# A change to a kernel

A Trainium2 kernel in raw Bass. Each change is traced through the code before it is run; then its result is given, and at the end why.

## The inputs

From the reference program:

~~~python
D_MODEL = 1024
BATCH = 1
SEQ = 1024
DEPTH = 1
CHUNK = 64
N_META = 16
Q_BLOCK = 128
NEG_INF = -1e30
RMS_EPS = 1e-6
ROPE_BASE = 10000.0
MLA_HEADS = 8
MLA_Q_LORA = 256
MLA_KV_LORA = 128
MLA_NOPE = 64
MLA_ROPE = 32
MLA_V = 64
DSA_HEADS = 8
DSA_HEAD_DIM = 64
IDX_HEADS = 8
IDX_DIM = 64
K_SEL_MAX = 256
REL_BUCKETS = 32
REL_MAX_DIST = 128
N_GROUPS = 4
EXPERTS_PER_GROUP = 8
N_EXPERTS = N_GROUPS * EXPERTS_PER_GROUP
TOP_K_EXPERTS = 2
D_EXPERT = 256
MOE_BLOCK = 128
IN_SPLITS = (
    MLA_Q_LORA,
    MLA_KV_LORA,
    MLA_ROPE,
    DSA_HEADS * DSA_HEAD_DIM,
    DSA_HEADS * DSA_HEAD_DIM,
    DSA_HEADS * DSA_HEAD_DIM,
    IDX_HEADS * IDX_DIM,
    IDX_DIM,
    IDX_HEADS,
    D_MODEL,
    D_MODEL,
)
IN_COLS = (MLA_Q_LORA + MLA_KV_LORA + MLA_ROPE + 3 * DSA_HEADS * DSA_HEAD_DIM
           + IDX_HEADS * IDX_DIM + IDX_DIM + IDX_HEADS + 2 * D_MODEL)
kernel_name = "hybrid_mla_dsa_hmoe_chunk_causal"
_drawn_inputs = setup_inputs
def setup_inputs(seed: int = 0) -> dict:
    key = jax.random.key(seed)
    ks = jax.random.split(key, 24)
    f32 = jnp.float32
    nrm = lambda k, shape, fan: jax.random.normal(k, shape, f32) * (fan ** -0.5)
    gain = lambda k, shape: 1.0 + 0.05 * jax.random.normal(k, shape, f32)
    H_A_OUT = MLA_HEADS * MLA_V
    H_B_OUT = DSA_HEADS * DSA_HEAD_DIM
    return {
        "x": jax.random.normal(ks[0], (BATCH, SEQ, D_MODEL), f32),
        "meta_tokens": jax.random.normal(ks[1], (N_META, D_MODEL), f32),
        "norm_mix_g": gain(ks[2], (DEPTH, D_MODEL)),
        "w_in": nrm(ks[3], (DEPTH, D_MODEL, IN_COLS), D_MODEL),
        "mla_cq_norm_g": gain(ks[4], (DEPTH, MLA_Q_LORA)),
        "mla_ckv_norm_g": gain(ks[5], (DEPTH, MLA_KV_LORA)),
        "w_mla_uq": nrm(ks[6], (DEPTH, MLA_Q_LORA, MLA_HEADS * (MLA_NOPE + MLA_ROPE)), MLA_Q_LORA),
        "w_mla_ukv": nrm(ks[7], (DEPTH, MLA_KV_LORA, MLA_HEADS * (MLA_NOPE + MLA_V)), MLA_KV_LORA),
        "w_branch_a": nrm(ks[8], (DEPTH, H_A_OUT, D_MODEL), H_A_OUT),
        "w_branch_b": nrm(ks[9], (DEPTH, H_B_OUT, D_MODEL), H_B_OUT),
        "w_out": nrm(ks[10], (DEPTH, D_MODEL, D_MODEL), D_MODEL),
        "rel_bias": 0.5 * jax.random.normal(ks[11], (REL_BUCKETS, DSA_HEADS), f32),
        "norm_ffn_g": gain(ks[12], (DEPTH, D_MODEL)),
        "w_router_group": nrm(ks[13], (DEPTH, D_MODEL, N_GROUPS), D_MODEL),
        "b_router_group": 0.01 * jax.random.normal(ks[14], (DEPTH, N_GROUPS), f32),
        "w_router_expert": nrm(ks[15], (DEPTH, D_MODEL, N_EXPERTS), D_MODEL),
        "b_router_expert": 0.01 * jax.random.normal(ks[16], (DEPTH, N_EXPERTS), f32),
        "w_exp_gate": nrm(ks[17], (DEPTH, N_EXPERTS, D_MODEL, D_EXPERT), D_MODEL),
        "w_exp_up": nrm(ks[18], (DEPTH, N_EXPERTS, D_MODEL, D_EXPERT), D_MODEL),
        "w_exp_down": nrm(ks[19], (DEPTH, N_EXPERTS, D_EXPERT, D_MODEL), D_EXPERT),
        "norm_final_g": gain(ks[20], (D_MODEL,)),
    }
def setup_inputs(seed=0):
    import zlib
    import numpy as np
    out = dict(_drawn_inputs(seed))
    spreads = {}
    factors = {'mla_cq_norm_g': 3.721,
     'mla_ckv_norm_g': 3.914,
     'b_router_group': 13.826,
     'b_router_expert': 13.754,
     'rel_bias': 3.605}
    for name, (base, spread) in spreads.items():
        noise = np.random.default_rng([zlib.crc32(name.encode()), seed]).standard_normal(out[name].shape)
        drawn = base * np.exp(spread * noise) if base else spread * noise
        out[name] = __import__('jax').numpy.asarray(drawn.astype(out[name].dtype))
    for name, factor in factors.items():
        out[name] = (out[name] * factor).astype(out[name].dtype)
    return out
~~~

## The kernel

This version passes the check below. Parts that the changes do not touch are left out, as marked.

~~~python
from contextlib import ExitStack
import numpy as np
import concourse.bass as bass
from concourse import mybir
ALU = mybir.AluOpType
ACT = mybir.ActivationFunctionType
AX = mybir.AxisListType
F32 = mybir.dt.float32
F32R = mybir.dt.float32r
BF16 = mybir.dt.bfloat16
I32 = mybir.dt.int32
P = 128
D = 1024
T = 1024
META = 16
L = META + T
KT = D // P
# ... lines 18 to 20 left out
QL, KVL, ROPE, NOPE, VD = 256, 128, 32, 64, 64
H = 8
# ... lines 23 to 26 left out
BUCKETS, MAXD = 32, 128
# ... lines 28 to 32 left out
REL = L + P
# ... lines 34 to 37 left out
def constants():
# ... lines 39 to 50 left out
    for at, table in ((K_COS, np.cos(ang)), (K_SIN, np.sin(ang))):
# ... lines 52 to 61 left out
    hot = np.zeros((BUCKETS, REL), np.float32)
    hot[bucket, np.arange(REL)] = 1.0
    return c, hot
def hybrid_layer(nc, a, out):
    ctx = ExitStack()
    with ctx:
        base = (nc.sbuf_base if isinstance(nc.sbuf_base, int) else nc.sbuf_base()) + 31 & ~31
        def at(name, shape, dt, off):
            return nc.alloc_sbuf_tensor_at(name, shape, dt, offset=base + off)
        in_use = []
        def sem(name):
            in_use.append(nc.alloc_semaphore(name=name))
            return in_use[-1]
        def recycle():
            with nc.Block() as blk:
                @blk.gpsimd
                def _(pool):
# ... lines 79 to 88 left out
        def dram(name, shape, dt):
            return nc.dram_tensor(name, shape, dt, kind="Internal").ap()
        ps = ctx.enter_context(nc.psum_tensor("ps", [P, 8, 512], F32))
# ... lines 92 to 97 stand in the diff
        xn2_d = dram("xn2_d", (T, D), F32)
        ys_d = dram("ys_d", (2 * T, D), F32)
# ... lines 100 to 106 left out
        R_H, R_Q, R_K, R_V = 12288, 12288 + 33280, 12288 + 33280 + 32768, 12288 + 2 * 33280 + 32768
        R_M = R_V + 18432
        R_S = R_M + 9472
        R_W = R_S + 18944
        R_X = R_W + 33280
# ... lines 112 to 144 left out
        KTa = at("KTa", [P, H, L], F32, R_K)
        Va = at("Va", [P, 9, H * VD], F32, R_V)
# ... lines 147 to 153 left out
        hot = at("hot", [BUCKETS, REL], F32, R_S + 12288)
        rb32 = at("rb32", [BUCKETS, H], F32, R_S + 16960)
        wiT = at("wiT", [P, L], F32, R_M)
        relf = at("relf", [H, REL], F32, R_M + 4160)
# ... lines 158 to 165 left out
        g_raw, g_rest, g_lead = ([at(f"g_{nm}{k}", [P, KT, 256], dt, R_W + 16384 * k + off) for k in range(2)]
                                 for nm, dt, off in (("raw", F32, 0), ("rest", F32R, 0), ("lead", F32R, 8192)))
        eqm = at("eqm", [P, L], F32, R_I)
        cum = at("cum", [P, L], F32, R_I + 4160)
        one = at("one", [P, L], F32, R_I + 8320)
        lr_raw, lr_rest = (at(nm, [P, KT, LR], dt, R_I + 12480) for nm, dt in (("lr_raw", F32), ("lr_rest", F32R)))
        lr_lead = at("lr_lead", [P, KT, LR], F32R, R_I + 12480 + 13312)
        cqT = at("cqT", [P, 2, T], F32, R_X)
        ckvT = at("ckvT", [P, L], F32, R_X + 8192)
        krT = at("krT", [P, L], F32, R_X + 12352)
        lrn = [at(f"lrn{k}", [P, LR], F32, R_X + 16512 + 1664 * k) for k in range(2)]
        rtmp = at("rtmp", [P, 4, H, 16], F32, R_OT)
# ... lines 178 to 184 stand in the diff
        KH = [at(f"KH{k}", [P, L], F32R, R_H + 16640 + 4160 * k) for k in range(2)]
        KL = [at(f"KL{k}", [P, L], F32R, R_H + 16640 + 8320 + 4160 * k) for k in range(2)]
# ... lines 187 to 195 left out
        scale_a = float((NOPE + ROPE) ** -0.5)
# ... lines 197 to 218 left out
        item_of = {item: q for q, item in enumerate(items)}
# ... lines 220 to 225 left out
        def chunks(w):
            edge = 0 if w <= 512 else w // 2 if w <= 1024 else (w - 512) // 2
            cuts = [0] + list(range(edge, w, 512)) * (edge > 0) + [w]
# ... lines 229 to 238 stand in the diff
            sem, ["s_kww", "s_kwh", "s_kwl", "s_wh", "s_wl", "s_lrw", "s_lrh", "s_lrl"])
        s_ij, s_ie, s_il, s_wp, s_wi, s_lg, s_re, s_sc = map(
            sem, ["s_ij", "s_ie", "s_il", "s_wp", "s_wi", "s_lg", "s_re", "s_sc"])
        s_gj, s_ge, s_tk, s_fl, s_uw = map(sem, ["s_gj", "s_ge", "s_tk", "s_fl", "s_uw"])
        s_gds = [sem(f"s_gd{k}") for k in range(4)]
        s_lsq, s_lv, s_lrs, s_lsc, s_lc, s_ln, s_kz = map(
            sem, ["s_lsq", "s_lv", "s_lrs", "s_lsc", "s_lc", "s_ln", "s_kz"])
        s_qp, s_qn, s_qc, s_qt, s_qea, s_qed, s_kv, s_kva, s_kvd, s_h0, s_h1 = map(
            sem, ["s_qp", "s_qn", "s_qc", "s_qt", "s_qea", "s_qed", "s_kv", "s_kva", "s_kvd", "s_h0", "s_h1"])
# ... lines 248 to 250 left out
        def search(dve, done, k, turns):
            per = nsel + 4
            with dve.Fori(0, turns) as it:
                dve.wait_ge(done, it * per + k)
                for i in range(first, NB):
                    count(dve, i, candf[:, i:i + 1], ALU.is_ge).then_inc(done, 1)
                dve.wait_ge(done, it * per + (k + nsel))
                dve.tensor_scalar(rej[:, first:NB], cnt[:, first:NB], KSEL - 0.5, bitf[:, 0:1],
                                  ALU.is_lt, ALU.mult).then_inc(done, 1)
                dve.wait_ge(done, it * per + (k + nsel + 1))
                dve.tensor_scalar(bitf[:, :], bitf[:, :], 0.5, None, ALU.mult).then_inc(done, 1)
                dve.wait_ge(done, it * per + (k + nsel + 2))
                dve.tensor_copy(biti[:, :], bitf[:, :]).then_inc(done, 1)
                dve.wait_ge(done, it * per + (k + nsel + 3))
                dve.scalar_tensor_tensor(cand[:, first:NB], cand[:, first:NB], biti[:, 0:1],
                                         rej[:, first:NB], ALU.bitwise_xor,
                                         ALU.bitwise_xor).then_inc(done, 1)
            k += turns * per
            dve.wait_ge(done, k)
            return k
        with block() as blk:
            @blk.sync
            def _(sp):
                def rows_in(b):
                    if b >= 4:
                        sp.wait_ge(s_xn, b - 3)
                    src = a["x"][0, P * b:P * (b + 1), :] if b < NB else a["meta_tokens"]
                    sp.dma_start(xb[b % 4][0:rows[b], :], src).then_inc(s_xs[b % 4], 16)
# ... lines 279 to 293 stand in the diff
                    rows_in(b)
                with nc.allow_non_contiguous_dma("index key weights, 288 bytes a row"):
                    sp.dma_start(kw_raw[:, :, :], w_in[:, :, C_KI:C_KI + 72]).then_inc(s_kww, 16)
                sp.dma_start(gcq[:, :], a["mla_cq_norm_g"][0].rearrange("(k p) -> p k", p=P),
# ... lines 298 to 305 stand in the diff
                for n, (kind, p, t, (lo, hi)) in enumerate(jobs):
                    if n == EARLY:
# ... lines 308 to 313 left out
                    elif kind == "q":
                        dst, src = qb_d[2 * (p - 12) + t, :, lo - META:hi - META], src[:, 0:hi - lo]
                    elif kind == "k":
# ... lines 317 to 320 left out
                    if n == last_job[p]:
                        if p + 2 < NP:
                            piece_in(p + 2)
# ... lines 324 to 331 stand in the diff
                    r = rows[b]
                    pe.wait_ge(s_xn, b + 1)
                    for half in range(2):
                        n = 2 * b + half
                        if n >= 4:
                            pe.wait_ge(s_hl, n - 3)
                        for k in range(4):
                            c = P * (4 * half + k)
                            mm = pe.transpose(ps[:, n % 4, P * k:P * k + r], xn[b % 2][0:r, c:c + P],
                                              ident[0:r, 0:r])
                        mm.then_inc(s_tr, 1)
                def three(dst, x, y, k):
# ... lines 344 to 350 stand in the diff
                    if n >= 4:
                        pe.wait_ge(s_il, 2 * (n - 3))
                    if kind == "q":
                        pe.wait_ge(s_wl, p + 1)
                        rows_out, (lo, hi) = P, halves[part]
                        wl, wr_, c = g_lead[p], g_rest[p], slice(P * t, P * (t + 1))
                    else:
                        pe.wait_ge(s_kwl, 1)
                        rows_out, (lo, hi) = 72, thirds[part]
                        wl, wr_, c = kw_lead, kw_rest, slice(0, 72)
                    pe.wait_ge(s_hl, 18 if kind == "k" else 8 * (part + 1))
# ... lines 362 to 368 stand in the diff
                    if 0 in ks:
                        if n == first_job[p]:
                            pe.wait_ge(s_wl, p + 1)
# ... lines 372 to 377 left out
                    w_lead, w_rest = (w[p % 2] for w in (g_lead, g_rest))
# ... lines 379 to 387 left out
                def latents(q, b):
                    r, own = rows[b], slice(cols[b], cols[b] + rows[b])
                    pe.wait_ge(s_lrl, 1)
                    pe.wait_ge(s_ge, q - 7)
                    for k in range(KT):
# ... lines 393 to 395 left out
                def latent_rows(q, b):
                    r, bank = rows[b], item_bank(q)
                    pe.wait_ge(s_ge, q - 7)
                    pe.wait_ge(s_ln, b + 1)
# ... lines 400 to 420 stand in the diff
                    mm = pe.transpose(ps[:, 7, H * b:H * (b + 1)], wiT[64:72, cols[b]:cols[b] + P],
                                      ident[64:72, 64:72])
                mm.then_inc(s_wp, 1)
                for n, (i, h) in enumerate(steps):
# ... lines 425 to 427 left out
                    for part, keys in enumerate((KiHi, KiLo)):
                        for lo, hi in chunks(WID[i])[1]:
                            mm = pe.matmul(flat[:, o + lo:o + hi], Qi2[:, h, P * i:P * (i + 1)],
# ... lines 431 to 436 left out
                for q in range(EARLY, NI):
                    kind, n = items[q]
                    if kind == "job":
                        job(q, n, range(KT))
                    elif kind == "lr":
# ... lines 442 to 444 left out
                def q_transposes(b):
# ... lines 446 to 449 left out
                    for h in range(H):
                        mm = pe.transpose(ps[0:QKD, 2 * (b % 2) + h // 4, P * (h % 4):P * (h % 4 + 1)],
# ... lines 452 to 458 stand in the diff
                    o = (4 + 2 * (b % 2)) * 512
                    for c, n in ((0, 512), (512, 256)):
                        for k in range(2):
                            mm = pe.matmul(flat[:, o + c:o + c + n], cqT[:, k, P * b:P * (b + 1)],
                                           wuq[:, k, c:c + n], start=(k == 0), stop=(k == 1))
                    mm.then_inc(s_qp, 1)
# ... lines 465 to 485 stand in the diff
                dve.wait_ge(s_qt, b + 1)
# ... lines 487 to 503 stand in the diff
                    act.wait_ge(s_gws[p % 2], 16 * (p // 2 + 1))
                    if p >= 2:
                        act.wait_ge(s_wl, p - 1)
                    act.copy(g_lead[p % 2][:, :, :], g_raw[p % 2][:, :, :]).then_inc(s_wh, 1)
                def rows_lead(b):
                    r = rows[b]
                    for half in range(2):
                        n = 2 * b + half
                        act.wait_ge(s_tr, n + 1)
                        src = ps[:, n % 4, :].rearrange("p (k n) -> p k n", k=4)[:, :, 0:r]
                        act.copy(hHi[:, 4 * half:4 * half + 4, cols[b]:cols[b] + r], src).then_inc(s_hh, 1)
                def idx_out(n):
                    kind, p, t, part = idx_jobs[n]
                    act.wait_ge(s_ij, n + 1)
                    bank = ps[:, 4 + n % 4, :]
                    if kind == "q":
                        for u in range(2):
                            act.copy(Qi2[64 * u:64 * (u + 1), 4 * p + 2 * t + u, 512 * part:512 * (part + 1)],
                                     bank[64 * u:64 * (u + 1), :]).then_inc(s_ie, 1)
                    else:
                        lo, hi = thirds[part]
                        act.copy(wiT[64:72, lo:hi], bank[64:72, 0:hi - lo]).then_inc(s_wp, 1)
                        for u in range(2):
                            act.copy(KiHi[64 * u:64 * (u + 1), lo:hi], bank[0:64, 0:hi - lo]).then_inc(s_ie, 1)
                def job_out(q, n):
# ... lines 529 to 537 left out
                    elif kind == "k":
                        act.copy(dst, src).then_inc(s_ge, 1)
                    else:
                        act.copy(stage[n % 4][0:hi - lo, 0:256], ps[0:hi - lo, item_bank(q), 0:256]).then_inc(s_ge, 1)
                    if n == first_job[p] + 1 and 3 <= p < NP - 1:
                        lead(p + 1)
                def latents_out(q, b):
                    r = rows[b]
                    bank = ps[0:r, item_bank(q), :]
# ... lines 547 to 549 left out
                    act.copy(lrn[b % 2][0:r, :], bank[:, 0:LR]).then_inc(s_lsq, 1)
# ... lines 551 to 555 left out
                    else:
                        act.copy(ss[0:r, 2 * b:2 * b + 1], con[0:r, 0:1]).then_inc(s_lsq, 1)
# ... lines 558 to 562 left out
                def latent_rows_out(q, b):
                    r, bank = rows[b], ps[:, item_bank(q), :]
                    act.wait_ge(s_gj, q + 1)
                    if b < NB:
                        for k in range(2):
                            act.activation(cqT[:, k, P * b:P * (b + 1)], bank[:, P * k:P * (k + 1)], ACT.Copy,
                                           scale=gcq[:, k:k + 1]).then_inc(s_lc, 1)
                    act.activation(ckvT[:, cols[b]:cols[b] + r], bank[:, 256:256 + r], ACT.Copy,
                                   scale=gckv[:, 0:1]).then_inc(s_lc, 1)
                    act.copy(krT[NOPE:QKD, cols[b]:cols[b] + r], bank[NOPE:QKD, 384:384 + r]).then_inc(s_ge, 1)
                for b in range(9):
                    act.wait_ge(s_xs[b % 4], 16 * (b // 4 + 1))
                    if b:
# ... lines 576 to 605 stand in the diff
                act.wait_ge(s_sc, NSTEP)
                for q in range(EARLY, NI):
                    kind, n = items[q]
                    if kind == "job":
                        job_out(q, n)
                        if n == EARLY + 1:
                            act.wait_ge(s_lrw, 16)
                            act.copy(lr_lead[:, :, :], lr_raw[:, :, :]).then_inc(s_lrh, 1)
                    elif kind == "lr":
# ... lines 615 to 618 left out
                for k in range(2):
                    act.copy(KH[k][NOPE:QKD, :], krT[NOPE:QKD, :]).then_inc(s_h0, 1)
                for b in range(NB):
                    act.wait_ge(s_qt, b + 1)
                    src = ps[0:QKD, 2 * (b % 2), :].rearrange("p (h n) -> p h n", h=4)
                    act.mul(QTa[0:QKD, 0:4, P * b:P * (b + 1)], src, scale_a).then_inc(s_qea, 1)
# ... lines 625 to 638 stand in the diff
                def rest(p):
                    pool.wait_ge(s_wh, p + 1)
                    pool.tensor_tensor(g_rest[p % 2][:, :, :], g_raw[p % 2][:, :, :],
                                       g_lead[p % 2][:, :, :].bitcast(F32), ALU.subtract).then_inc(s_wl, 1)
# ... lines 643 to 677 left out
                pool.memset(nhalf[:, :], -0.5).then_inc(s_nh, 1)
                for k in range(2):
                    link(pool.memset(krx[k][:, 0:NOPE], 0.0))
                pool.wait_ge(s_nh, 1)
                for b in range(9):
                    r = rows[b]
                    pool.wait_ge(s_sq, b + 1)
                    pool.tensor_scalar(var[0:r, b:b + 1], ss[0:r, b:b + 1], 1.0 / D, EPS,
                                       ALU.mult, ALU.add).then_inc(s_var, 1)
# ... lines 687 to 701 stand in the diff
                at_job = {b: jobs[LATE + b][1] for b in range(9)}
                p = 5
                for b in range(9):
                    while p < NP and p <= at_job[b] + 1:
                        rest(p)
                        p += 1
                    latents_norm(b)
                while p < NP:
                    rest(p)
                    p += 1
            @blk.vector
            def _(dve):
                def rows_rest(b):
                    r = rows[b]
                    for half in range(2):
                        n = 2 * b + half
                        dve.wait_ge(s_hh, n + 1)
                        src = ps[:, n % 4, :].rearrange("p (k n) -> p k n", k=4)[:, :, 0:r]
# ... lines 720 to 725 stand in the diff
                    if b >= 2:
                        dve.wait_ge(s_tr, 2 * (b - 1))
# ... lines 728 to 735 stand in the diff
                dve.tensor_copy(dmaskb[:, :], con[:, K_DM:K_DM + 64]).then_inc(s_cb, 1)
                dve.tensor_copy(upperb[:, :], con[:, K_U:K_U + P]).then_inc(s_cb, 1)
                dve.memset(onesb[:, :], 1.0).then_inc(s_cb, 1)
                for n, (kind, p, t, part) in enumerate(idx_jobs):
                    bank = ps[:, 4 + n % 4, :]
                    dve.wait_ge(s_ie, 2 * (n + 1))
                    if kind == "q":
                        for u in range(2):
                            c, j = slice(512 * part, 512 * (part + 1)), 4 * p + 2 * t + u
                            lead = Qi2[64 * u:64 * (u + 1), j, c].bitcast(F32)
                            dve.tensor_tensor(Qi2[64 * (1 - u):64 * (2 - u), j, c],
                                              bank[64 * u:64 * (u + 1), :], lead, ALU.subtract).then_inc(s_il, 1)
                    else:
                        lo, hi = thirds[part]
# ... lines 750 to 755 stand in the diff
                dve.wait_ge(s_wi, 1)
# ... lines 757 to 762 stand in the diff
                        dve.tensor_scalar(dst, rt[n % 4][:, 0:WID[i]], w, None, ALU.mult).then_inc(s_sc, 1)
                    else:
# ... lines 765 to 768 left out
                for i in range(NB):
                    dve.memset(score[0:64, OFF[i + 1] - 64:OFF[i + 1]], NEG).then_inc(s_sc, 1)
# ... lines 771 to 777 stand in the diff
                dve.wait_ge(s_tk, k)
                dve.tensor_scalar(rej[:, first:NB], cnt[:, first:NB], KSEL - 0.5, -1.0, ALU.is_lt,
# ... lines 780 to 831 left out
                for k in range(2):
                    dve.tensor_tensor(KL[k][NOPE:QKD, :], krT[NOPE:QKD, :], KH[k][NOPE:QKD, :].bitcast(F32),
                                      ALU.subtract).then_inc(s_h1, 1)
                for b in range(NB):
# ... lines 836 to 839 left out
                    q = flat[:, o:o + H * QKD].rearrange("p (h c) -> p h c", h=H)
                    link(dve.tensor_copy(qtok[b % 2][:, :, 0:NOPE], q[:, :, 0:NOPE]))
                    c = cosv[:, b, :].unsqueeze(1).to_broadcast([P, H, 16])
                    s = sinv[:, b, :].unsqueeze(1).to_broadcast([P, H, 16])
# ... lines 844 to 848 left out
                    if b >= 1:
                        q_out(dve, b - 1)
# ... lines 851 to 863 stand in the diff
        VS = [at(f"VS{k}", [P, 9, 2 * VD], F32R, R_W + 16384 + 7168 + 4608 * k) for k in range(2)]
        px_lo = [at(f"px{i}", [P, P * (i + 2)], F32, R_W + 16384 + 512 * ((0, 2, 5, 9)[i])) for i in range(4)]
        px_hi = [[at(f"px{nm}{i}", [P, P * (i + 2)], F32, home + 512 * (0, 6, 13, 21)[i - 4]) for i in range(4, NB)]
                 for nm, home in (("a", R_S), ("b", R_H))]
# ... lines 868 to 871 left out
        otmp = [at(f"otmp{k}", [P, 4, VD], F32, R_S + 16384 + 1024 * k) for k in range(2)]
        OaT = at("OaT", [P, 4, T], F32, R_W)
        ObT = at("ObT", [P, 4, T], F32, R_S)
        KR = [at(f"KR{k}", [P, L], F32, R_K + 4160 * k) for k in range(2)]
# ... lines 876 to 881 left out
        def load_branch_weights(sp, piece, done):
            for br, name in enumerate(("w_branch_a", "w_branch_b")):
                sp.dma_start(wbr[piece % 2][:, br, :, :], a[name][0].rearrange("(k p) c -> p k c", p=P)
                             [:, :, 256 * piece:256 * (piece + 1)]).then_inc(done, 16)
        s_qr, s_kr, s_vd, s_tb = ([sem(f"s_{nm}{k}") for k in range(2)] for nm in ("qr", "kr", "vd", "tb"))
        s_wb = sem("s_wb")
# ... lines 888 to 929 left out
        (s_qk, s_mx, s_ml, s_ex, s_t, s_ld, s_rs, s_pv, s_ot, s_qa, s_rc, s_om, s_oe, s_z, s_vz, s_hl, s_hr, s_vl,
         s_vr) = map(sem, ["s_qk", "s_mx", "s_ml", "s_ex", "s_t", "s_ld", "s_rs", "s_pv", "s_ot", "s_qa", "s_rc",
                           "s_om", "s_oe", "s_z", "s_vz", "s_hs", "s_hr", "s_vl", "s_vr"])
        with block() as blk:
            @blk.sync
            def _(sp):
                for h in range(H):
# ... lines 937 to 956 left out
                    sp.dma_start(VR[k][0:META, 8, :], vb_d[T:L, c]).then_inc(s_vd[k], 16)
# ... lines 958 to 962 left out
            def _(pe):
                def qk(g):
# ... lines 965 to 977 left out
                    _, parts = chunks(w)
# ... lines 979 to 998 left out
                def turn(k):
# ... lines 1000 to 1015 left out
                    bank = bank_of(k)
# ... lines 1017 to 1046 left out
            def _(act):
# ... lines 1048 to 1060 left out
                for k in range(len(turns)):
                    kind, s, t = turns[k]
                    if kind == "p":
# ... lines 1064 to 1067 left out
                        act.copy(pH[n % RING][:, lo:512], bank_of(k)[:, lo:512]).then_inc(s_ld, 1)
                    elif kind == "o":
                        act.wait_ge(s_t, k + 1)
                        to, j = (ObT, s // 4 - 4) if sparse(s) else (OaT, s // 4)
                        act.copy(to[:, j, 512 * (s % 2):512 * (s % 2 + 1)], bank_of(k)).then_inc(s_oe, 1)
                    for before in pv_after[k]:
                        done = turns[before][1]
# ... lines 1075 to 1077 left out
                        if done >= 2:
                            act.wait_ge(s_t, turn_of[("q", done - 2, 0)] + 1)
                        act.copy(oT[done % 2][:, :], ps[:, 7, :]).then_inc(s_ot, 1)
# ... lines 1081 to 1083 left out
            def _(dve):
# ... lines 1085 to 1116 left out
                for k in range(len(turns)):
                    kind, s, t = turns[k]
                    if kind == "p":
# ... lines 1120 to 1127 left out
                        dve.tensor_tensor(pL[n % RING][:, lo:512], bank_of(k)[:, lo:512],
                                          pH[n % RING][:, lo:512].bitcast(F32), ALU.subtract).then_inc(s_rs, 1)
# ... lines 1130 to 1138 left out
            def _(pool):
# ... lines 1140 to 1150 left out
                def values(hh):
# ... lines 1152 to 1159 left out
                    pool.tensor_copy(to[:, 0:8, 0:VD], raw[:, 0:8, :]).then_inc(s_vl, 1)
                    pool.tensor_copy(to[0:META, 8, 0:VD], raw[0:META, 8, :]).then_inc(s_vl, 1)
                    pool.wait_ge(s_vl, 2 * (hh + 1))
                    pool.tensor_tensor(to[:, 0:8, VD:2 * VD], raw[:, 0:8, :], to[:, 0:8, 0:VD].bitcast(F32),
                                       ALU.subtract).then_inc(s_vr, 1)
                    pool.tensor_tensor(to[0:META, 8, VD:2 * VD], raw[0:META, 8, :], to[0:META, 8, 0:VD].bitcast(F32),
                                       ALU.subtract).then_inc(s_vr, 1)
                def queries(hh):
                    k = hh % 2
                    if hh < H:
                        pool.tensor_copy(q_lead[k][0:QKD, :], QTa[0:QKD, hh, :]).then_inc(s_hl, 1)
                        pool.wait_ge(s_hl, 2 * hh - 1)
                        pool.tensor_tensor(q_rest[k][0:QKD, :], QTa[0:QKD, hh, :], q_lead[k][0:QKD, :].bitcast(F32),
                                           ALU.subtract).then_inc(s_hr, 1)
                    else:
                        pool.wait_ge(s_qr[k], 32 * ((hh - H) // 2 + 1))
                        pool.tensor_copy(QS[k][:, :], QR[k][:, :]).then_inc(s_hl, 1)
                        pool.wait_ge(s_hl, 2 * hh - 1)
                        pool.tensor_tensor(QS[k][64:128, :], QR[k][64:128, :], QS[k][64:128, :].bitcast(F32),
                                           ALU.subtract).then_inc(s_hr, 1)
                        pool.wait_ge(s_hr, 2 * hh - 1)
                def keys(hh):
# ... lines 1182 to 1187 left out
                    pool.tensor_copy(KH[k][0:rows_k, :], raw).then_inc(s_hl, 1)
                    pool.wait_ge(s_hl, 2 * hh)
                    pool.tensor_tensor(KL[k][0:rows_k, :], raw, KH[k][0:rows_k, :].bitcast(F32),
                                       ALU.subtract).then_inc(s_hr, 1)
# ... lines 1192 to 1209 left out
        with block() as blk:
            @blk.gpsimd
            def _(pool):
# ... lines 1213 to 1218 left out
        s_ow, s_ol = sem("s_ow"), sem("s_ol")
        def wo_leading(act, n):
            half, lo, hi = wo_part[n]
            act.copy(wo_lead[n][:, :, :], wo[half][:, :, lo:hi]).then_inc(s_ow, 1)
        def wo_remainder(dve, n):
            half, lo, hi = wo_part[n]
            dve.wait_ge(s_ow, n + 1)
            dve.tensor_tensor(wo_rest[half][:, :, lo:hi], wo[half][:, :, lo:hi],
                              wo_lead[n][:, :, :].bitcast(F32), ALU.subtract).then_inc(s_ol, 1)
# ... lines 1228 to 1242 left out
        s_yh, s_yl = sem("s_yh"), sem("s_yl")
        x2 = [at(f"x2{k}", [P, D], F32, R_W + 4096 * k) for k in range(2)]
        x2T = [at(f"x2T{k}", [P, KT, P], F32, R_W + 8192 + 4096 * k) for k in range(2)]
        s_wo, s_gt, s_bp, s_y1, s_y2, s_y3, s_bw, s_bh, s_bl, s_oh, s_ol2 = map(
            sem, ["s_wo", "s_gt", "s_bp", "s_y1", "s_y2", "s_y3", "s_bw", "s_bh", "s_bl", "s_oh", "s_ol2"])
        s_gts = [s_gt, sem("s_gt1")]
        s_gf, s_wr, s_xr, s_op, s_h1, s_s2, s_v2, s_r2, s_x2, s_xo, s_t2, s_t2a, s_t2d, s_rp, s_rl, s_rb = map(
            sem, ["s_gf", "s_wr", "s_xr", "s_op", "s_h1", "s_s2", "s_v2", "s_r2", "s_x2", "s_xo", "s_t2",
                  "s_t2a", "s_t2d", "s_rp", "s_rl", "s_rb"])
        s_xrs, s_xos = [s_xr, sem("s_xr1")], [s_xo, sem("s_xo1")]
        JOBS = 16
        with block() as blk:
            @blk.sync
            def _(sp):
                for n in range(JOBS):
# ... lines 1258 to 1263 left out
                    if n == 1:
# ... lines 1265 to 1272 left out
                        sp.dma_start(rbias[:, 0:4], a["b_router_group"].to_broadcast([P, 4])).then_inc(s_rb, 16)
# ... lines 1274 to 1291 left out
            def _(pe):
# ... lines 1293 to 1356 left out
            def _(act):
# ... lines 1358 to 1364 left out
                def rows_lead(br, part, k):
                    c = slice(512 * part, 512 * (part + 1))
                    act.copy(o_lead[br][:, k:k + 2, c], (OaT, ObT)[br][:, k:k + 2, c]).then_inc(s_oh, 1)
# ... lines 1368 to 1404 left out
            def _(dve):
# ... lines 1406 to 1481 left out
            def _(pool):
# ... lines 1483 to 1517 left out
def moe_tables(nc, at, sem, block, ps, con, rl, upperb, onesb, R_H, wts):
# ... lines 1519 to 1543 left out
    both = t("r_both", NB, NE, dt=BF16)
# ... lines 1545 to 1558 left out
    tokf, hi, emp, tok2 = (t(f"r_tok{k}", NBLK) for k in range(4))
# ... lines 1560 to 1571 left out
    with block() as blk:
        @blk.sync
        def _(sp):
# ... lines 1575 to 1578 left out
        def _(act):
# ... lines 1580 to 1584 left out
        def _(pe):
# ... lines 1586 to 1601 left out
        def _(dve):
# ... lines 1603 to 1742 left out
def experts(nc, a, at, sem, block, ps, flat, con, h1, nhalf, tabs, xn2_d, ys_d, out, R_H, R_K, ss, var, rstd,
# ... lines 1744 to 1754 left out
    wk = [at(f"wk{k}", [P, 1], F32, R_H + 896 + 32 * k) for k in range(2)]
# ... lines 1756 to 1762 left out
    S = {n: sem(n) for n in names}
    G = [sem(f"m_g{u}") for u in range(U)]
    ST = [S["m_st"], sem("m_st1")]
    with block() as blk:
        @blk.sync
        def _(sp):
# ... lines 1769 to 1783 left out
        def _(pool):
# ... lines 1785 to 1863 left out
        def _(pe):
# ... lines 1865 to 1882 left out
        def _(act):
            def lead(n, turn_n, u, part, first):
                if part == 0:
                    act.wait_ge(WG[u], turn_n * 32 + 32)
                if not first:
                    act.wait_ge(S["m_gp"], n * 4 + (part - 3))
                act.copy(w_lead[part][:, :, :, :], wgu[u][:, :, 2 * part:2 * part + 2, :]).then_inc(S["m_wl"], 1)
# ... lines 1890 to 1932 left out
        def _(dve):
            def rest(n, u, part):
                dve.wait_ge(S["m_wl"], n * 4 + (part + 1))
                dve.tensor_tensor(w_rest[u][:, :, 2 * part:2 * part + 2, :], wgu[u][:, :, 2 * part:2 * part + 2, :],
                                  w_lead[part][:, :, :, :].bitcast(F32), ALU.subtract).then_inc(S["m_wr"], 1)
# ... lines 1938 to 2008 left out
def overflow(nc, a, at, sem, block, ps, ident, xs, ye, xsT, sg, hm, hmT, tk, dk, wk, wts,
# ... lines 2010 to 2014 left out
    S = {n: sem(n) for n in names}
# ... lines 2016 to 2019 left out
    with block() as blk:
        @blk.sync
        def _(sp):
# ... lines 2023 to 2029 left out
        def _(pool):
# ... lines 2031 to 2050 left out
        def _(pe):
# ... lines 2052 to 2077 left out
        def _(act):
# ... lines 2079 to 2083 left out
        def _(dve):
# ... lines 2085 to 2101 left out
def final(nc, a, at, sem, block, h1, nhalf, ys_d, out, R_K, R_H, ss, var, rstd):
# ... lines 2103 to 2107 left out
    s_g, s_a1, s_a2, s_sq, s_v, s_r, s_o = map(sem, ["f_g", "f_a1", "f_a2", "f_sq", "f_v", "f_r", "f_o"])
    s_ls = [sem(f"f_l{b}") for b in range(NB)]
    s_sts = [sem(f"f_st{k}") for k in range(4)]
    with block() as blk:
        @blk.sync
        def _(sp):
# ... lines 2114 to 2121 left out
        def _(act):
# ... lines 2123 to 2132 left out
        def _(pool):
# ... lines 2134 to 2139 left out
        def _(dve):
# ... lines 2141 to 2159 left out
def kernel(**inputs):
# ... lines 2161 to 2163 left out
    con, hot = constants()
# ... lines 2165 to 2172 left out
~~~

## The check

Each version is built for the chip and then run in the instruction-level simulator with its race detector on. The run must end, and the outputs must be finite and agree with the reference within bounds. A version can fail by a data race, a semaphore race, a deadlock, NaN or inf, wrong values, a read of memory that it has not written, or a refusal by the build. The simulator fills memory that was never written with NaN and refuses most reads of bytes that still belong to an earlier tile. The race detector takes semaphore waits and drains, with what follows from them, as order. Queue order serves between TensorE's matmuls and transposes, except in the row-tile case below; on another engine it does not order a compute instruction's write after an earlier compute instruction's read, whatever the distance. It also counts as data races, when nothing orders them, two engines on one PSUM bank and 32-partition quadrant, reads included; two matmuls from different row tiles of one tiling mode into one bank and quadrant; and two Pool instructions in which different Q7 cores both read or both write the same 16 partitions, the cores being counted from each operand's start partition. A wait on an engine's compute instruction covers its earlier compute instructions. Most reads of SBUF or PSUM bytes last written under another tensor's name are refused, padding included.

## Change 1, to the kernel above

~~~diff
--- before.py
+++ after.py
@@ -92,6 +92,7 @@
         flat = ps[:, :, :].rearrange("p b n -> p (b n)")
         gates_d = dram("gates_d", (2 * KT, P, T), F32)
         rel_d = dram("rel_d", (H, P, REL), F32)
+        rel_s = dram("rel_s", (H, REL), F32)
         qb_d = dram("qb_d", (4, P, T), F32)
         kb_d = dram("kb_d", (4, P, L), F32)
         vb_d = dram("vb_d", (L, H * HD), F32)
@@ -178,7 +179,7 @@
         lrj = at("lrj", [P, QL], F32, R_OT + 2048)
         krx = [at(f"krx{k}", [P, 96], F32, R_OT + 3072 + 384 * k) for k in range(2)]
         wuq = at("wuq", [P, 2, H * QKD], F32, R_W)
-        wukv = at("wukv", [P, H * 128], F32, R_W + 6144)
+        wuk, wuv = (at(nm, [P, H * 64], F32, R_W + 6144 + off) for nm, off in (("wuk", 0), ("wuv", 2048)))
         qtok = [at(f"qtok{k}", [P, H, QKD], F32, R_W + 10240 + 3072 * k) for k in range(2)]
         q_lead = [at(f"q_lead{k}", [P, T], F32R, R_H + 4096 * k) for k in range(2)]
         q_rest = [at(f"q_rest{k}", [P, T], F32R, R_H + 8192 + 4096 * k) for k in range(2)]
@@ -229,10 +230,10 @@
             return (512 - edge) % 512, list(zip(cuts, cuts[1:]))
         def step_at(n):
             return (1024 * (n % 3) if n < WIDE else 1536 * (n % 2)) + chunks(WID[steps[n][0]])[0]
-        kv_jobs = [("k", h, n) for h in range(H) for n in range(3)] + [("v", t, 0) for t in range(9)]
+        kv_jobs = [("k", h, n) for h in range(0, H, 2) for n in range(3)] + [("v", t, 0) for t in range(9)]
         (s_con, s_gain, s_gb, s_sq, s_nh, s_var, s_rstd, s_xn, s_tr, s_hh, s_hl, s_cb, s_rel, s_relp, s_relc,
-         s_reld) = map(sem, ["s_con", "s_gain", "s_gb", "s_sq", "s_nh", "s_var", "s_rstd", "s_xn", "s_tr", "s_hh",
-                             "s_hl", "s_cb", "s_rel", "s_relp", "s_relc", "s_reld"])
+         s_rels, s_reld) = map(sem, ["s_con", "s_gain", "s_gb", "s_sq", "s_nh", "s_var", "s_rstd", "s_xn", "s_tr", "s_hh",
+                             "s_hl", "s_cb", "s_rel", "s_relp", "s_relc", "s_rels", "s_reld"])
         s_xs = [sem(f"s_x{k}") for k in range(4)]
         s_gws = [sem(f"s_gw{k}") for k in range(2)]
         s_kww, s_kwh, s_kwl, s_wh, s_wl, s_lrw, s_lrh, s_lrl = map(
@@ -279,15 +280,15 @@
                 def piece_in(p):
                     c = piece_col[p]
                     sp.dma_start(g_raw[p % 2][:, :, :], w_in[:, :, c:c + 256]).then_inc(s_gws[p % 2], 16)
+                sp.dma_start(rb32[:, :], a["rel_bias"]).then_inc(s_rel, 16)
+                sp.dma_start(hot[:, :], a["hot"]).then_inc(s_rel, 16)
                 rows_in(0)
                 sp.dma_start(gmixb[:, :], a["norm_mix_g"].to_broadcast([P, D])).then_inc(s_gb, 16)
                 sp.dma_start(con[:, :], a["const"]).then_inc(s_con, 16)
                 rows_in(1)
                 rows_in(2)
+                rows_in(3)
                 piece_in(0)
-                rows_in(3)
-                sp.dma_start(rb32[:, :], a["rel_bias"]).then_inc(s_rel, 16)
-                sp.dma_start(hot[:, :], a["hot"]).then_inc(s_rel, 16)
                 rows_in(4)
                 piece_in(1)
                 for b in range(5, 9):
@@ -298,8 +299,6 @@
                              allow_slow_non_contiguous=True).then_inc(s_gain, 16)
                 sp.dma_start(gckv[:, :], a["mla_ckv_norm_g"][0].rearrange("(k p) -> p k", p=P),
                              allow_slow_non_contiguous=True).then_inc(s_gain, 16)
-                sp.wait_ge(s_relc, 1)
-                sp.dma_start(rel_d, relf[:, :].unsqueeze(1).to_broadcast([H, P, REL])).then_inc(s_reld, 16)
                 for p in range(2):
                     sp.wait_ge(s_ij, 6 + 2 * p)
                     piece_in(p + 2)
@@ -324,8 +323,10 @@
                         elif p == NP - 2:
                             sp.dma_start(wuq[:, :, :], a["w_mla_uq"][0].rearrange("(k p) c -> p k c", p=P)
                                          ).then_inc(s_uw, 16)
-                            sp.dma_start(wukv[:, :], a["w_mla_ukv"][0]).then_inc(s_uw, 16)
-                sp.wait_ge(s_reld, 16)
+                            ukv = a["w_mla_ukv"][0].rearrange("c (h n) -> c h n", h=H)
+                            for k, w in enumerate((wuk, wuv)):
+                                sp.dma_start(w[:, :].rearrange("p (h n) -> p h n", h=H),
+                                             ukv[:, :, 64 * k:64 * (k + 1)]).then_inc(s_uw, 16)
             @blk.tensor
             def _(pe):
                 def transposes(b):
@@ -344,7 +345,7 @@
                     pe.matmul(dst, x[0], y[0], start=(k == 0), stop=False)
                     pe.matmul(dst, x[0], y[1], start=False, stop=False)
                     return pe.matmul(dst, x[1], y[0], start=False, stop=(k == KT - 1))
-                def idx_job(n):
+                def idx_job(n, rows_between):
                     kind, p, t, part = idx_jobs[n]
                     if n < 3:
                         pe.wait_ge(s_relc, 1)
@@ -362,7 +363,10 @@
                     for k in range(KT):
                         mm = three(ps[0:rows_out, 4 + n % 4, 0:hi - lo], (wl[:, k, c], wr_[:, k, c]),
                                    (hHi[:, k, lo:hi], hLo[:, k, lo:hi]), k)
-                    mm.then_inc(s_ij, 1)
+                        if k == KT - 1:
+                            mm.then_inc(s_ij, 1)
+                        if k in rows_between:
+                            transposes(rows_between[k])
                 def job(q, n, ks):
                     kind, p, t, (lo, hi) = jobs[n]
                     bank = item_bank(q)
@@ -400,21 +404,16 @@
                     for k in range(0 if b < NB else 2, 3):
                         pe.transpose(ps[:, bank, P * k:P * k + r], lrn[b % 2][0:r, P * k:P * (k + 1)], ident[0:r, 0:r])
                     pe.transpose(ps[0:96, bank, 384:384 + r], krx[b % 2][0:r, :], ident[0:r, 0:r]).then_inc(s_gj, 1)
+                pe.wait_ge(s_rel, 32)
+                for c in range(0, REL, 512):
+                    n = min(512, REL - c)
+                    pe.matmul(flat[0:H, 4 * 512 + c:4 * 512 + c + n], rb32[:, :], hot[:, c:c + n],
+                              start=True, stop=True).then_inc(s_relp, 1)
                 pe.wait_ge(s_con, 16)
                 for b in range(4):
                     transposes(b)
-                    if b == 2:
-                        pe.wait_ge(s_rel, 32)
-                        for c in range(0, REL, 512):
-                            n = min(512, REL - c)
-                            pe.matmul(flat[0:H, 4 * 512 + c:4 * 512 + c + n], rb32[:, :], hot[:, c:c + n],
-                                      start=True, stop=True).then_inc(s_relp, 1)
                 for n in range(len(idx_jobs)):
-                    idx_job(n)
-                    if n < 4:
-                        transposes(4 + n)
-                    if n == 3:
-                        transposes(8)
+                    idx_job(n, {3: 4 + 2 * n, 7: 5 + 2 * n} if n < 2 else {3: 8} if n == 2 else {})
                 pe.wait_ge(s_il, 22)
                 pe.wait_ge(s_wp, 3)
                 for b in range(NB):
@@ -452,7 +451,7 @@
                                           qtok[b % 2][:, h, :], ident)
                     mm.then_inc(s_qt, 1)
                 pe.wait_ge(s_ge, NI)
-                pe.wait_ge(s_uw, 32)
+                pe.wait_ge(s_uw, 48)
                 for b in range(NB):
                     if b >= 2:
                         pe.wait_ge(s_qn, b - 1)
@@ -465,21 +464,18 @@
                     if b >= 1:
                         q_transposes(b - 1)
                 q_transposes(NB - 1)
-                wk = wukv[:, :].rearrange("p (h c) -> p h c", h=H)
                 for n, (kind, i, part) in enumerate(kv_jobs):
                     if n >= 4:
-                        if n % 2 == 0:
-                            pe.wait_ge(s_kva, n // 2 - 1)
-                        else:
-                            pe.wait_ge(s_kvd, n // 2 - 1)
+                        pe.wait_ge(s_kva, n - 3)
+                        pe.wait_ge(s_kvd, n - 3)
                     bank = ps[:, 4 + n % 4, :]
                     if kind == "k":
                         lo, hi = THIRD[part]
-                        mm = pe.matmul(bank[0:NOPE, 0:hi - lo], wk[:, i, 0:NOPE], ckvT[:, lo:hi],
+                        mm = pe.matmul(bank[:, 0:hi - lo], wuk[:, 64 * i:64 * (i + 2)], ckvT[:, lo:hi],
                                        start=True, stop=True)
                     else:
                         r = min(P, L - P * i)
-                        mm = pe.matmul(bank[0:r, :], ckvT[:, P * i:P * i + r], wk[:, :, NOPE:NOPE + VD],
+                        mm = pe.matmul(bank[0:r, :], ckvT[:, P * i:P * i + r], wuv[:, :],
                                        start=True, stop=True)
                     mm.then_inc(s_kv, 1)
             def q_out(dve, b):
@@ -487,17 +483,15 @@
                 src = ps[0:QKD, 2 * (b % 2) + 1, :].rearrange("p (h n) -> p h n", h=4)
                 dve.tensor_scalar(QTa[0:QKD, 4:8, P * b:P * (b + 1)], src, scale_a, None,
                                   ALU.mult).then_inc(s_qed, 1)
-            def kv_copy(eng, n, done):
+            def kv_copy(copy, u, n, done):
                 kind, i, part = kv_jobs[n]
-                eng.wait_ge(s_kv, n + 1)
                 bank = ps[:, 4 + n % 4, :]
-                copy = eng.copy if n % 2 == 0 else eng.tensor_copy
                 if kind == "k":
                     lo, hi = THIRD[part]
-                    copy(KTa[0:NOPE, i, lo:hi], bank[0:NOPE, 0:hi - lo]).then_inc(done, 1)
+                    copy(KTa[0:NOPE, i + u, lo:hi], bank[NOPE * u:NOPE * (u + 1), 0:hi - lo]).then_inc(done, 1)
                 else:
-                    r = min(P, L - P * i)
-                    copy(Va[0:r, i, :], bank[0:r, :]).then_inc(done, 1)
+                    r, c = min(P, L - P * i), slice(256 * u, 256 * (u + 1))
+                    copy(Va[0:r, i, c], bank[0:r, c]).then_inc(done, 1)
             @blk.scalar
             def _(act):
                 def lead(p):
@@ -576,30 +570,33 @@
                         act.wait_ge(s_sq, b)
                     act.activation(sqj[0:rows[b], :], xb[b % 4][0:rows[b], :], ACT.Square,
                                    accum_out=ss[0:rows[b], b:b + 1]).then_inc(s_sq, 1)
-                    if b >= 1:
-                        rows_lead(b - 1)
-                    if b == 2:
-                        lead(0)
-                    if b == 3:
+                    if b == 0:
                         act.wait_ge(s_relp, 3)
                         act.copy(relf[:, :], flat[0:H, 4 * 512:4 * 512 + REL]).then_inc(s_relc, 1)
-                    if b == 5:
+                        act.wait_ge(s_relc, 1)
+                        act.dma_start(rel_s, relf[:, :]).then_inc(s_rels, 16)
+                    else:
+                        rows_lead(b - 1)
+                    if b == 3:
+                        lead(0)
+                    if b == 6:
                         lead(1)
                 rows_lead(8)
                 act.wait_ge(s_kww, 16)
                 act.copy(kw_lead[:, :, :], kw_raw[:, :, :]).then_inc(s_kwh, 1)
                 for n in range(len(idx_jobs)):
                     idx_out(n)
-                    if n == 7:
-                        lead(2)
-                    if n == 9:
-                        lead(3)
+                lead(2)
+                act.wait_ge(s_rels, 16)
+                act.dma_start(rel_d, rel_s.unsqueeze(1).to_broadcast([H, P, REL])).then_inc(s_reld, 16)
                 for n, (i, h) in enumerate(steps):
                     act.wait_ge(s_lg, n + 1)
                     if n >= 4:
                         act.wait_ge(s_sc, n - 3)
                     o = step_at(n)
                     act.activation(rt[n % 4][:, 0:WID[i]], flat[:, o:o + WID[i]], ACT.Relu).then_inc(s_re, 1)
+                    if n == 12:
+                        lead(3)
                     if n % 16 == 15:
                         job_out(n // 16, n // 16)
                 act.wait_ge(s_gain, 32)
@@ -625,14 +622,14 @@
                 act.wait_ge(s_fl, DONE_FL)
                 for k in range(4):
                     act.wait_ge(s_gds[k], 16 * len(range(k, len(jobs), 4)))
-                for n in range(0, len(kv_jobs), 2):
-                    kv_copy(act, n, s_kva)
-                    if n == 4:
+                for n in range(len(kv_jobs)):
+                    act.wait_ge(s_kv, n + 1)
+                    kv_copy(act.copy, 0, n, s_kva)
+                    if n == 2:
                         act.wait_ge(s_qea, NB)
                         act.copy(q_lead[0][0:QKD, :], QTa[0:QKD, 0, :]).then_inc(s_h0, 1)
-                    if n == 8:
-                        act.wait_ge(s_kva, 2)
-                        act.wait_ge(s_kvd, 1)
+                    if n == 4:
+                        act.wait_ge(s_kva, 3)
                         act.copy(KH[0][0:NOPE, :], KTa[0:NOPE, 0, :]).then_inc(s_h0, 1)
             @blk.gpsimd
             def _(pool):
@@ -687,15 +684,10 @@
                     pool.wait_ge(s_var, b + 1)
                     pool.tensor_tensor(rstd[0:r, b:b + 1], var[0:r, b:b + 1], nhalf[0:r, b:b + 1],
                                        ALU.pow).then_inc(s_rstd, 1)
-                    if b == 3:
-                        rest(0)
-                    if b == 6:
-                        rest(1)
                 pool.wait_ge(s_kwh, 1)
                 pool.tensor_tensor(kw_rest[:, :, :], kw_raw[:, :, :], kw_lead[:, :, :].bitcast(F32),
                                    ALU.subtract).then_inc(s_kwl, 1)
-                for p in range(2, 5):
-                    rest(p)
+                rest(4)
                 pool.wait_ge(s_lrh, 1)
                 pool.tensor_tensor(lr_rest[:, :, :], lr_raw[:, :, :], lr_lead[:, :, :].bitcast(F32),
                                    ALU.subtract).then_inc(s_lrl, 1)
@@ -720,6 +712,10 @@
                         own = (slice(4 * half, 4 * half + 4), slice(cols[b], cols[b] + r))
                         dve.tensor_tensor(hLo[:, own[0], own[1]], src, hHi[:, own[0], own[1]].bitcast(F32),
                                           ALU.subtract).then_inc(s_hl, 1)
+                def rest(p):
+                    dve.wait_ge(s_wh, p + 1)
+                    dve.tensor_tensor(g_rest[p % 2][:, :, :], g_raw[p % 2][:, :, :],
+                                      g_lead[p % 2][:, :, :].bitcast(F32), ALU.subtract).then_inc(s_wl, 1)
                 dve.wait_ge(s_gb, 16)
                 for b in range(9):
                     dve.wait_ge(s_rstd, b + 1)
@@ -728,8 +724,12 @@
                     r = rows[b]
                     dve.scalar_tensor_tensor(xn[b % 2][0:r, :], xb[b % 4][0:r, :], rstd[0:r, b:b + 1],
                                              gmixb[0:r, :], ALU.mult, ALU.mult).then_inc(s_xn, 1)
+                    if b == 7:
+                        rest(1)
                     if b >= 1:
                         rows_rest(b - 1)
+                    if b == 4:
+                        rest(0)
                 rows_rest(8)
                 dve.wait_ge(s_con, 16)
                 dve.tensor_copy(identb[:, :], ident).then_inc(s_cb, 1)
@@ -750,6 +750,7 @@
                         for u in range(2):
                             dve.tensor_tensor(KiLo[64 * u:64 * (u + 1), lo:hi], bank[0:64, 0:hi - lo],
                                               KiHi[0:64, lo:hi].bitcast(F32), ALU.subtract).then_inc(s_il, 1)
+                rest(2)
                 dve.wait_ge(s_wp, 4)
                 dve.tensor_scalar(wi[:, :], ps[:, 7, 0:H * NB], float(H ** -0.5 * HD ** -0.5), None,
                                   ALU.mult).then_inc(s_wi, 1)
@@ -757,6 +758,8 @@
                 dve.wait_ge(s_relc, 1)
                 for n, (i, h) in enumerate(steps):
                     dve.wait_ge(s_re, n + 1)
+                    if n == 16:
+                        rest(3)
                     dst = score[:, OFF[i]:OFF[i + 1]]
                     w = wi[:, H * i + h:H * i + h + 1]
                     if h == 0:
@@ -771,7 +774,7 @@
                 dve.memset(bitf[:, :], float(1 << 30)).then_inc(s_tk, 1)
                 dve.memset(biti[:, :], 1 << 30).then_inc(s_tk, 1)
                 dve.wait_ge(s_sc, NSTEP + NB)
-                dve.wait_ge(s_reld, 16)
+                dve.wait_ge(s_rels, 16)
                 for i in range(first, NB):
                     count(dve, i, 0.0, ALU.is_ge).then_inc(s_tk, 1)
                 k = 2 + nsel
@@ -851,13 +854,14 @@
                 q_out(dve, NB - 1)
                 for k in range(4):
                     dve.wait_ge(s_gds[k], 16 * len(range(k, len(jobs), 4)))
-                for n in range(1, len(kv_jobs), 2):
-                    kv_copy(dve, n, s_kvd)
-                    if n == 7:
+                for n in range(len(kv_jobs)):
+                    dve.wait_ge(s_kv, n + 1)
+                    kv_copy(dve.tensor_copy, 1, n, s_kvd)
+                    if n == 4:
                         dve.wait_ge(s_h0, 3)
                         dve.tensor_tensor(q_rest[0][0:QKD, :], QTa[0:QKD, 0, :], q_lead[0][0:QKD, :].bitcast(F32),
                                           ALU.subtract).then_inc(s_h1, 1)
-                    if n == 13:
+                    if n == 7:
                         dve.wait_ge(s_h0, 4)
                         dve.tensor_tensor(KL[0][0:NOPE, :], KTa[0:NOPE, 0, :], KH[0][0:NOPE, :].bitcast(F32),
                                           ALU.subtract).then_inc(s_h1, 1)
~~~

### Trace

1. The diff by hunk.
 - DRAM `rel_s` is added.
 - `wukv` is split into `wuk` and `wuv`, 2048 bytes each.
 - `kv_jobs` goes from 24 k jobs to 12 (head pairs), plus 9 v jobs; `s_rels` is added.
 - SP: `rb32`/`hot` load first, `rows_in(3)` comes before `piece_in(0)`, and the `rel_d` DMA and both SP waits for it go. The uk/uv loads give `s_uw` 48.
 - PE: the rel matmuls come first; transposes of blocks 4 to 8 sit inside idx jobs 0 to 2; kv jobs are paired.
 - `kv_copy` takes `u`, and ACT and DVE each copy a half of every job.
 - ACT: `relf` is copied at b=0, `rel_s` and `rel_d` DMAs are issued, and the `lead` calls move.
 - Pool loses `rest(0..3)`; DVE gains them.
 - DVE waits for `s_rels` in place of `s_reld`.

2. Names. The sem list gains `s_rels` on both sides, between `s_relc` and `s_reld`, 17 on each. `wuk` takes R_W+6144 to 8192 and `wuv` 8192 to 10240, ending where `qtok` starts, so the space equals that of `wukv`. Each is written by its own DMA under its own name. `s_uw` gets 16 for `wuq` and 2×16, which is 48, matching `pe.wait_ge(s_uw, 48)`. This closes.

3. Could the front deadlock? PE first waits `s_rel` 32, from the first two SP DMAs. ACT at b=0 waits `s_relp` 3: REL is 1168, columns start at 0, 512 and 1024, so three increments come. `idx_job` n<3 waits `s_relc` 1 before banks 4 to 6 are reused. SP's `rows_in(4)` waits `s_xn` 1, and everything before it is free.

4. Transposes inside idx jobs: does one wait on something behind it? `idx_job(0)` needs `s_wl` 1 and, for part 0, `s_hl` 8. DVE does `rows_rest(3)` at b=4 (`s_hl` 8) and then `rest(0)`, which needs `lead(0)` at ACT b=3; that needs only `piece_in(0)`. At k=3 `transposes(4)` needs `s_xn` 5, given at DVE b=4, and `s_hl` 5 and 6. At k=7 `transposes(5)` needs `s_xn` 6; DVE b=5 needs `s_tr` 8, given by blocks 0 to 3. `idx_job(1)` does blocks 6 and 7: `s_xn` 8 comes at b=7 before `rest(1)`, and `s_hl` 11 and 12 come from `rows_rest(5)` at b=6. `rest(1)` needs `lead(1)`, at ACT b=6 after `rows_lead(5)`, which needs `s_tr` 12 from block 5. Block 8 in `idx_job(2)` needs `s_xn` 9, DVE b=8; if that job needs `s_wl` 2, it is given at b=7 with no dependence on block 8. The `idx_jobs` order is left out, but the old placement after jobs 0 to 3 fits part 0 for these. No cycle is seen.

5. Does the split of `rest` between DVE and Pool let `s_wl` be met by the wrong increment? DVE gives 1 to 4 (p=0..3) in order, and Pool gives the fifth. Pool's `rest(4)` waits `s_wh` 5, from `lead(4)`, called in `job_out` after a job of piece 3; the first job of that piece, ahead of it on PE, waited `s_wl` 4. So the fifth cannot precede the fourth.

6. `lead(2)` needs `s_wl` 1 and the third piece; SP issues that after `s_ij` 6, reached before `idx_out` ends. `rest(2)` follows the DVE idx loop. `lead(3)` at step 12 needs `s_wl` 2; `rest(3)` on DVE at step 16 comes after ACT step 16, whose `s_sc` need is 13. `job_out(0)` at n=15 involves piece 0 work only as far as shown. This closes.

7. The rel path. ACT writes `relf`, waits `s_relc` 1, and issues the `rel_s` DMA. It waits `s_rels` 16 before the `rel_d` DMA reads `rel_s`, so the read after write is ordered. DVE's `s_rels` 16 wait guards reuse of `relf`, now read only by the first DMA. But who waits for `s_reld`? Both printed waits, SP's at the block end and DVE's, are removed. The readers of `rel_d` and lines 187-195 and others are left out, so whether another wait covers it cannot be settled from the printed lines. It is an open risk at the next block and at the recycling of semaphores.

8. kv matmuls. A k job for pair i uses `wuk[:, 64*i:64*(i+2)]`, 128 columns, giving 128 output partitions: head i on 0-63 and head i+1 on 64-127. The v job takes `wuv[:, :]`, 512 columns in head order. Values agree with the old layout. For n=4 PE waits `s_kva` 1 and `s_kvd` 1, the release of bank 4 by job 0; for n=20, 17 and 17, the release by job 16. Those counts are right.

9. The copies: can ACT and DVE meet in a bank? Both loops run over every n with `wait_ge(s_kv, n + 1)` as their entry. For k, n=0: ACT reads `bank[0:64]`, quadrants 0 and 1, and DVE reads `bank[64:128]`, quadrants 2 and 3. The Trainium skill's PSUM page says different quadrants of one bank may be accessed at once, so the k jobs close.

10. For v, n=12, i=0: bank 4, r=128. ACT does `copy(Va[0:r, i, c], bank[0:r, c])` with c = 0:256, and DVE does the same with c = 256:512. Both read partitions 0-127 of bank 4, all four quadrants in common. Is there an order between them? ACT's increment of `s_kva` is waited for by PE only (and by ACT's own `s_kva` 3), and DVE's `s_kvd` by PE only. DVE's waits on `s_h0` stand at n=4 and n=7 and cover ACT's n≤4 copies, not n=12. ACT has no wait on DVE here. So nothing orders the two reads of job 12. The same holds for n=13..19 and for n=20 (r=16, i=8, quadrant 0). The PSUM page states that disjoint columns of one bank × quadrant still collide, ScalarE read with VectorE read included. The old code gave each job to one engine, by parity.

11. Head 0's lead and rest. ACT's KH[0] copy after n=4 waits `s_kva` 3, its own thirds of head 0. DVE's `s_h0` 4 at n=7 covers it: two krT copies, `q_lead`, KH. DVE at n=4 needs `s_h0` 3, after ACT n=2; PE can reach job 4 by then. No cycle.

12. Weighing: step 10 is a bank conflict present on every schedule, nine jobs long, closed by no line. The unwaited `rel_d` write in step 7 is a further possible race, later and partly unseen. The front shows no deadlock. The forecast is a data race reported on the PSUM reads of the v jobs.

Verdict before the run: it fails with a data race (chance of passing: 4 in 100).

### Result

The version failed with a data race.

~~~text
PsumBankConflict: PSUM bank conflict (core 0): Activation READ(ps) and the earlier DVE READ(ps) both use PSUM bank 4, partitions 0-31, and nothing orders them: the earlier instruction is DVE instruction #616 and engine Activation is only synchronized with DVE instructions through #612.
Prior Instruction I-4815 : DVE TensorCopy wait:S[s_kv]>=13 out=[dt.float32@Va_79_set+256:[[4608, 128], [1, 256]]] in=[dt.float32@ps_set+2304:[[4096, 128], [1, 256]]]  update:S[s_kvd]++1
Current Instruction I-3971 : ACT TensorCopy wait:S[s_kv]>=13 out=[dt.float32@Va_79_set:[[4608, 128], [1, 256]]] in=[dt.float32@ps_set+2048:[[4096, 128], [1, 256]]]  update:S[s_kva]++1
~~~

## Trying a fix

Step 10 found it: both copies wait for `s_kv` 13, so n=12, bank 4; offset 2048 is ACT's, 2304 DVE's. Splitting v jobs by 64 partitions separates quadrants; tile 8's 16 rows need ACT alone. Step 7's missing `s_reld` wait is also restored, on the issuing engine.

~~~diff
--- before.py
+++ after.py
@@ -491,6 +491,7 @@
                     copy(KTa[0:NOPE, i + u, lo:hi], bank[NOPE * u:NOPE * (u + 1), 0:hi - lo]).then_inc(done, 1)
                 else:
-                    r, c = min(P, L - P * i), slice(256 * u, 256 * (u + 1))
-                    copy(Va[0:r, i, c], bank[0:r, c]).then_inc(done, 1)
+                    lo, hi = 64 * u, min(64 * (u + 1), L - P * i)
+                    if lo < hi:
+                        copy(Va[lo:hi, i, :], bank[lo:hi, :]).then_inc(done, 1)
             @blk.scalar
             def _(act):
@@ -623,4 +624,5 @@
                 for k in range(4):
                     act.wait_ge(s_gds[k], 16 * len(range(k, len(jobs), 4)))
+                act.wait_ge(s_reld, 16)
                 for n in range(len(kv_jobs)):
                     act.wait_ge(s_kv, n + 1)
~~~

For i=0..7 ACT reads quadrants 0 and 1, DVE quadrants 2 and 3, all 512 columns. At i=8 ACT copies rows 0 to 15 and DVE nothing, so `s_kvd` ends at 20; PE's last wait asks for 17. The `s_reld` wait follows a DMA ACT issued much earlier, so it adds no cycle. The remaining risk is a hidden race in the moved `rest` calls or a left-out wait for the full `s_kvd`. Chance of passing: 84 in 100.

The patched version passed the check.

The run confirms that the partition split removes the reported conflict, and no other fault showed; the patched version was not run on a chip. This cures the fault: both engines still share eight of the nine `v` jobs, and only the last, with 16 rows, goes to ACT alone. No run tested the `s_reld` wait alone, so the need for it is not proven.

## Why change 1 failed

The rule, in the Trainium skill's PSUM page, goes by bank and 32-partition quadrant, reads against reads included, so disjoint columns do not help. The kernel before the change gave each job to a single engine by the parity of `n`. A chip is harmed too: the page measures ScalarE-read with VectorE-read collisions raising the error and mostly returning wrong data.

The trace in hindsight. Step 10 decided the case, and steps 8 and 9 hold as well. One aside is wrong: step 6 ties `job_out(0)` to piece 0, but pieces 0 and 1 feed the index jobs, SP issues the loads of pieces 2 and 3 over them after six and eight index jobs, and ACT's `lead(2)` overwrites piece 0's `g_lead[0]` before its steps, so job 0 cannot use piece 0; the forecast does not rest on this. Step 7 left `s_reld` open because lines are out of sight; the failing run stopped at the bank conflict, so whether that alone would fail is not run. The patched version has `act.wait_ge(s_reld, 16)` ahead of ACT's kv copies, so the doubt does not apply there. Step 4 rested on the left-out order of `idx_jobs` and step 6 on left-out job lines; the patched version keeps those lines, so the simulator found no deadlock in them.

To carry over. When the evacuation of a PSUM bank is split between ScalarE and VectorE, check that the halves lie in different 32-partition quadrants or that a wait orders them; splitting by columns leaves both engines in the same bank and quadrant.
